# A change to a kernel

A Trainium2 kernel in raw Bass. Each change is traced through the code before it is run; then its result is given, and at the end why.

## The inputs

From the reference program:

~~~python
D_MODEL = 1024
BATCH = 1
SEQ = 1024
DEPTH = 1
EPS = 1e-6
RWKV_HEADS = 8
RWKV_HEAD_DIM = 64
D_RWKV = RWKV_HEADS * RWKV_HEAD_DIM
DECAY_LORA = 64
AAA_LORA = 64
GATE_LORA = 128
LN_X_EPS = 64e-5
MLA_HEADS = 8
QK_NOPE_DIM = 64
QK_ROPE_DIM = 32
QK_HEAD_DIM = QK_NOPE_DIM + QK_ROPE_DIM
V_HEAD_DIM = 64
D_MLA = MLA_HEADS * V_HEAD_DIM
Q_LORA = 256
KV_LORA = 128
ROPE_THETA = 10000.0
Q_BLOCK = 128
RWKV_COLS = 3 * D_RWKV + DECAY_LORA + AAA_LORA + GATE_LORA
MLA_COLS = Q_LORA + KV_LORA + QK_ROPE_DIM
N_BRANCHES = 2
D_IN = RWKV_COLS + MLA_COLS + N_BRANCHES * D_MODEL
D_BRANCH = 512
N_GROUPS = 4
EXPERTS_PER_GROUP = 8
N_EXPERTS = N_GROUPS * EXPERTS_PER_GROUP
TOP_K = 2
D_EXPERT = 256
kernel_name = "hybrid_rwkv7_mla_hmoe_adaln_block"
~~~

The reference program's inputs, by name, type and shape:

~~~text
x: float32 [1, 1024, 1024]
c: float32 [1, 1024]
positions: int32 [1, 1024]
w_ada: float32 [1, 1024, 6144]
b_ada: float32 [1, 6144]
g_norm_mix: float32 [1, 1024]
w_in: float32 [1, 1024, 4256]
mu_shift: float32 [1, 1792]
w0: float32 [1, 512]
w_decay_up: float32 [1, 64, 512]
a0: float32 [1, 512]
w_a_up: float32 [1, 64, 512]
w_g_up: float32 [1, 128, 512]
k_k: float32 [1, 512]
k_a: float32 [1, 512]
r_k: float32 [1, 8, 64]
ln_x_w: float32 [1, 512]
ln_x_b: float32 [1, 512]
g_q_a: float32 [1, 256]
w_uq: float32 [1, 256, 768]
g_kv_a: float32 [1, 128]
w_ukv: float32 [1, 128, 1024]
q_norm: float32 [1, 96]
k_norm: float32 [1, 96]
w_branch: float32 [1, 2, 512, 1024]
w_out: float32 [1, 1024, 1024]
g_norm_ffn: float32 [1, 1024]
w_router_group: float32 [1, 1024, 4]
b_router_group: float32 [1, 4]
w_router_expert: float32 [1, 1024, 32]
b_router_expert: float32 [1, 32]
w_e_gate: float32 [1, 32, 1024, 256]
w_e_up: float32 [1, 32, 1024, 256]
w_e_down: float32 [1, 32, 256, 1024]
~~~

## The kernel

This version passes the check below. Parts that the changes do not touch are left out, as marked.

~~~python
import math
from contextlib import ExitStack, contextmanager
import numpy as np
import concourse.bass as bass
from concourse import mybir
P = 128
D = 1024
SEQ = 1024
KD = D // P
NT = SEQ // P
EPS = 1e-6
HEADS = 8
N = 64
D_RWKV = HEADS * N
CT = D_RWKV // P
# ... lines 16 to 28 left out
CHUNK = 64
# ... lines 30 to 120 left out
def build(nc, x, c, w_ada, b_ada, g_norm_mix, g_norm_ffn, w_decay_up, w_a_up, w_g_up, g_q_a, w_uq, g_kv_a,
# ... lines 122 to 132 left out
    with ctx:
        def sb(st, name, shape, dt=f32):
# ... lines 135 to 162 left out
        ps = ctx.enter_context(nc.psum_tensor("ps", [P, 8, 512], f32))
# ... lines 164 to 180 left out
        def C(name):
            a, b = CONST[name]
            return cst[:, a:b]
# ... lines 184 to 190 left out
        class Rows:
# ... lines 192 to 201 left out
            def load_bias(self, sp):
                for j, part in enumerate(QUARTERS):
                    sp.dma_start(self.row[part], b_ada[:, self.cols(j)].broadcast_to([32, 512])).then_inc(self.b_in, 16)
# ... lines 205 to 212 left out
            def products(self, pe, k):
                if k == 0:
                    pe.wait_ge(self.rep_s, 1)
                pe.wait_ge(self.w_in[k % NW], 16 * (k // NW + 1))
                for j, part in enumerate(QUARTERS):
                    m = nc.tensor.matmul(ps[part, self.bank], self.crep[:, k], self.wbuf[:, k % NW, j],
                                         start=(k == 0), stop=(k == KD - 1))
                m.then_inc(self.mm, 1)
# ... lines 221 to 224 left out
            def store(self, sp, count):
                sp.wait_ge(self.done, count)
                for j, part in enumerate(QUARTERS):
                    sp.dma_start(mod_dram[:, self.cols(j)], self.row[part.start:part.start + 1]).then_inc(self.out, 16)
# ... lines 229 to 283 left out
        with phase() as st:
            hh = sb(st, "hh", [P, KD, SEQ], f32r)
# ... lines 286 to 304 left out
            with nc.Block() as block:
# ... lines 306 to 333 left out
                def _(act):
# ... lines 335 to 337 left out
                    def mla_out(t):
                        act.wait_ge(mla_mm, t + 1)
                        nc.scalar.activation(zm[:, t], ps[:, 4 + t % 2, 0:MLA_COLS], ACT.Copy).then_inc(mla_ev, 1)
# ... lines 341 to 349 left out
                    for t in range(NT):
# ... lines 351 to 353 left out
                        for g in range(2):
                            act.wait_ge(tr, 2 * t + g + 1)
                            ks = slice(4 * g, 4 * g + 4)
                            got = ps[:, 2 * (t % 2) + g].rearrange("p (a b) -> p a b", a=4)
                            nc.scalar.activation(stage[:, t % 2, ks], got, ACT.Copy)
                            high_part(hh[:, ks, t * P:(t + 1) * P], got).then_inc(h_hi, 1)
# ... lines 360 to 373 left out
                    def column_tile(i, b):
                        act.wait_ge(z_mm, 2 * i + (b + 1))
                        nc.scalar.activation(zT[:, bass.ds(2 * i + b, 1), 1:SEQ + 1],
                                             ps[:, 2 * b:2 * b + 2].rearrange("p a n -> p (a n)").unsqueeze(1),
                                             ACT.Copy).then_inc(z_ev, 1)
# ... lines 379 to 385 left out
                def _(dve):
# ... lines 387 to 390 left out
                    def tile_low(t):
                        dve.wait_ge(h_hi, 2 * t + 2)
                        cols = slice(t * P, (t + 1) * P)
                        low_part(hl[:, :, cols], stage[:, t % 2], hh[:, :, cols]).then_inc(h_lo, 1)
                    for half in range(2):
                        cols = slice(4 * half, 4 * half + 4)
                        dve.wait_ge(ssq, 4 * half + 4)
                        nc.vector.tensor_scalar(rs[:, cols], ss[:, cols], 1.0 / D, EPS, ALU.mult, ALU.add)\
                          .then_inc(rstd, 1)
                        dve.wait_ge(root, half + 1)
                        nc.vector.reciprocal(rs[:, cols], rs[:, cols]).then_inc(rstd, 1)
                        dve.wait_ge(rstd, 2 * half + 2)
# ... lines 403 to 435 left out
                def _(pe):
# ... lines 437 to 461 left out
                    def column_tile(b):
                        for n in range(2):
                            at = slice(n * 512, (n + 1) * 512)
# ... lines 465 to 576 left out
        with phase() as st:
# ... lines 578 to 583 left out
            nb = sb(st, "nb", [P, 2, HEADS, 2, N])
            mats = sb(st, "mats", [P, 2, HEADS, 4, CHUNK])
            off = sb(st, "off", [P, 2, 4, CHUNK])
            xx = sb(st, "xx", [P, HEADS, CHUNK])
            inverses = sb(st, "inverses", [P, 3, HEADS, CHUNK])
            wu = sb(st, "wu", [P, HEADS, 2, N])
            pt = sb(st, "pt", [P, CT, P])
            mt = sb(st, "mt", [P, 2, CT, N])
            rk = sb(st, "rk", [P, CT, P])
            S = sb(st, "S", [P, 2, CT, N])
            dg1 = sb(st, "dg1", [P, 2, CT, N])
            headrk = zT[:, WA, 0:CT * P].rearrange("p (c n) -> p c n", c=CT)
            dg = (zT[:, WA, 512:1024].rearrange("p (h c n) -> p h c n", c=CT, h=2), dg1[:])
            bk = (bd, ex[:, 1])
            ends = (ce, ex[:, 3])
            def nr(j):
                return factors[:, 0:2 + j % 2:1 + j % 2].rearrange("p a c n -> p c a n")
            def tt(j):
                return inverses[:, 0:2 + j % 2:1 + j % 2].rearrange("p a h n -> p h a n")
# ... lines 603 to 610 stand in the diff
            assert PER["off"] == 2 * NL
            def head(h):
                return h // 2, slice(64 * (h % 2), 64 * (h % 2) + 64)
            def chunks_first(ap):
# ... lines 615 to 622 stand in the diff
                return slice(j * P, (j + 1) * P), slice(j * P + 1, (j + 1) * P + 1)
            PERIODS = range(-1, NT + 1)
            def inv(j):
                return 0 <= j < NT
            def step(n):
                return 0 <= n < NT
            with nc.Block() as block:
                @block.gpsimd
                def _(pool):
                    def wait(name, j, n):
                        pool.wait_ge(sm[name], j * PER[name] + n)
# ... lines 634 to 647 left out
                    def decays(n):
                        wait("ex", n, 2)
                        if n >= 2:
                            wait("mp_ev", n - 2, 1)
                        for ch in range(2):
                            end = ex[:, 0, :, (ch + 1) * CHUNK - 1:(ch + 1) * CHUNK]
                            nc.gpsimd.tensor_tensor(dg[n % 2][:, ch], C("id64").unsqueeze(1).broadcast_to([P, CT, N]),
                                                    end.broadcast_to([P, CT, N]), ALU.mult).then_inc(sm["dg"], 1)
                    def inner_blocks(n):
                        for g in range(2):
                            hs = slice(4 * g, 4 * g + 4)
                            wait("pair_ev", n, 2 * g + 2)
                            if n >= 2:
                                wait("wu", n - 2, g + 1)
                            nc.gpsimd.tensor_tensor(tt(n)[:, hs, 1], mats[:, n % 2, hs, 0],
                                                    C("up1").unsqueeze(1).broadcast_to([P, 4, CHUNK]), ALU.mult)\
                              .then_inc(sm["t0"], 1)
                            wait("t0", n, 2 * g + 1)
                            nc.gpsimd.tensor_tensor(tt(n)[:, hs, 1], tt(n)[:, hs, 1],
                                                    C("id64").unsqueeze(1).broadcast_to([P, 4, CHUNK]), ALU.add)\
                              .then_inc(sm["t0"], 1)
                    def outer_blocks(n, l):
# ... lines 670 to 678 stand in the diff
                    prepare(0)
                    for j in PERIODS:
                        n = j + 1
                        if inv(j):
                            outer_blocks(j, 1)
                        if step(n):
                            chunk_ends(n)
                        if inv(j):
                            outer_blocks(j, 2)
                        if step(n):
# ... lines 689 to 698 left out
                def _(act):
                    def wait(name, j, n):
                        act.wait_ge(sm[name], j * PER[name] + n)
                    def exponentials(n):
                        wait("pre", n, 2)
                        if n:
                            wait("pair", n - 1, 2)
                        nc.scalar.activation(ex[:, 2:4], ex[:, 2:4], ACT.Exp, scale=DECAY).then_inc(sm["ex"], 1)
# ... lines 707 to 722 stand in the diff
                        nc.scalar.activation(S[:, 1 - ch].rearrange("p c n -> p (c n)"), ps[:, AB[ch], 0:CT * N],
                                             ACT.Copy).then_inc(sm["st_ev"], 1)
                    def token_rows(n, i, ready, count, bank, done):
                        wait(ready, n, count)
                        nc.scalar.activation(tok[:, n % 2, i].rearrange("p c n -> p (c n)"), ps[:, bank], ACT.Copy)\
                           .then_inc(sm[done], 1)
                    for j in PERIODS:
                        n, q = j + 1, j - 1
                        if inv(j):
                            first_inverse(j)
                            wait("bv", j, 1)
                            nc.scalar.activation(nb[:, j % 2, :, 1], ps[:, EB[1]].rearrange("p (h n) -> p h n", n=N),
                                                 ACT.Copy).then_inc(sm["bv_ev"], 1)
# ... lines 736 to 741 left out
                        if step(n):
                            token_rows(n, 2, "trv", 1, EB[0], "tokv")
                            wait("trn", n, 1)
                            nc.scalar.activation(nb[:, n % 2, :, 0], ps[:, EB[0]].rearrange("p (h n) -> p h n", n=N),
                                                 ACT.Copy).then_inc(sm["nb"], 1)
                            token_rows(n, 0, "trc", 1, EB[1], "tokc")
                        if inv(j):
                            half_products(j, 3)
                        if step(q):
                            state(q, 0)
                        if step(n):
                            token_rows(n, 1, "trc", 2, EB[0], "tokc")
# ... lines 754 to 769 stand in the diff
                        dve.wait_ge(sm[name], j * PER[name] + n)
                    nc.vector.memset(S[:], 0.0).then_inc(init, 1)
                    for c_ in range(CT):
                        nc.vector.tensor_scalar(headrk[:, c_], C("heads"), PC("r_k", c_), None, ALU.mult)\
                          .then_inc(init, 1)
                    def scans(n):
                        if n:
                            wait("mul", n - 1, 4)
# ... lines 778 to 789 left out
                    def row_factors(n):
# ... lines 791 to 795 left out
                        if n >= 2:
                            wait("mp_ev", n - 2, 2)
# ... lines 798 to 805 left out
                    def bonus(n):
# ... lines 807 to 809 left out
                        nc.vector.tensor_tensor(v, v,
                                                ps[:, EB[1]].rearrange("p (c n) -> p c n", c=CT), ALU.mult)\
                          .then_inc(sm["bon_ev"], 1)
                    def masks(n, g):
                        wait("pair", n, g + 1)
                        for hp in range(2):
                            nc.vector.tensor_tensor(by_parity(n)[:, hp, 2 * g:2 * g + 2],
                                                    ps[:, EB[hp]].rearrange("p (c m) -> p c m", c=2),
# ... lines 818 to 829 stand in the diff
                        both = ps[:, AB[0]:AB[1] + 1]
                        nc.vector.tensor_tensor(mt[:].rearrange("p a c n -> p a (c n)"), both[:, :, 0:CT * N],
                                                dg[q % 2].rearrange("p a c n -> p a (c n)"), ALU.add)\
                          .then_inc(sm["mp_ev"], 1)
                        nc.vector.tensor_tensor(chunks_first(pt[:]),
                                                both[:, :, CT * N:].rearrange("p a (c n) -> p a c n", c=CT),
                                                chunks_first(nr(q)[:, :, 1]), ALU.add).then_inc(sm["mp_ev"], 1)
                    scans(0)
# ... lines 838 to 866 left out
                def _(pe):
                    def wait(name, j, n):
                        pe.wait_ge(sm[name], j * PER[name] + n)
# ... lines 870 to 874 left out
                    def value_rows(n):
                        if n:
                            wait("pair_ev", n - 1, 3)
                        four_transposes(EB[0], zT[:, V0:V0 + CT, tokens_of(n)[1]], "trv")
                    def bonus(n):
                        wait("rk", n, 1)
                        if n:
                            wait("bv_ev", n - 1, 1)
# ... lines 883 to 890 left out
                    def end_rows(n, i):
                        wait("ce", n, i + 1)
                        if i:
                            wait("nb", n, 1)
# ... lines 895 to 897 left out
                    def pair_products(n, g):
                        if g == 0:
                            wait("mul", n, 4)
                            wait("tokc", n, 2)
                        else:
                            wait("pair_ev", n, 2)
                        for c_ in (2 * g, 2 * g + 1):
                            for i, src in enumerate(bk):
                                for hp in range(2):
                                    half = slice(64 * hp, 64 * hp + 64)
                                    for rows in CHROWS:
                                        at = (c_ % 2) * 4 * CHUNK + i * 2 * CHUNK
                                        m = nc.tensor.matmul(
                                            ps[rows, EB[hp], at:at + 2 * CHUNK].rearrange("p (a n) -> p a n", a=2),
                                            src[half, c_, rows], nr(n)[half, c_, :, rows], start=True, stop=True)
                        m.then_inc(sm["pair"], 1)
                    def value_sums(n):
                        wait("pair_ev", n, 4)
                        for h in range(HEADS):
                            for rows in CHROWS:
                                m = nc.tensor.matmul(ps[rows, EB[1], h * N:(h + 1) * N], mats[rows, n % 2, h, 2],
# ... lines 919 to 969 stand in the diff
                    def transitions(q):
                        wait("wu_ev", q, 2)
                        if q:
                            wait("st_ev", q - 1, 2)
                        for c_ in range(CT):
                            for ch, rows in enumerate(CHROWS):
                                for h in (2 * c_, 2 * c_ + 1):
                                    half = head(h)[1]
                                    nc.tensor.matmul(ps[half, AB[ch], c_ * N:(c_ + 1) * N], wu[rows, h, 0],
                                                     tok_rows(q, 0, h)[rows], start=True, stop=True)
                        for c_ in range(CT):
                            for ch, rows in enumerate(CHROWS):
                                for h in (2 * c_, 2 * c_ + 1):
                                    half = head(h)[1]
# ... lines 984 to 1005 stand in the diff
                        for c_ in range(CT):
                            at = slice(c_ * N, (c_ + 1) * N)
                            for ch, rows in enumerate(CHROWS):
                                for h in (2 * c_, 2 * c_ + 1):
                                    half = head(h)[1]
                                    if part == 0:
                                        nc.tensor.matmul(ps[half, AB[ch], at], tok_rows(q, 0, h)[rows], wu[rows, h, 1],
                                                         start=(c_ == 0), stop=False, skip_group_check=True)
                                    else:
                                        m = nc.tensor.matmul(ps[half, AB[ch], at], tok_rows(q, 1, h)[rows],
                                                             tok_rows(q, 2, h)[rows], start=False, stop=False,
                                                             skip_group_check=True)
                        if part:
                            m.then_inc(sm["si"], 1)
                    def state(q, ch):
                        if ch:
                            wait("st_ev", q, 1)
                        else:
                            wait("si", q, 1)
                        for h in range(HEADS):
                            c_, half = head(h)
# ... lines 1027 to 1042 stand in the diff
                            first_inverse(j)
                        if step(q):
                            transitions(q)
                        if inv(j):
                            half_products(j, 0)
                        if step(q):
                            inner_outputs(q, 0)
                        if inv(j):
                            products(j, 0)
                        if step(q):
# ... lines 1053 to 1066 left out
                        if inv(j):
                            products(j, 2)
                        if step(n):
                            key_rows(n)
                            end_rows(n, 0)
                        if inv(j):
                            half_products(j, 3)
                        if step(q):
                            state(q, 0)
                        if step(n):
                            end_rows(n, 1)
                        if inv(j):
# ... lines 1079 to 1095 stand in the diff
                            value_sums(n)
        kst.close()
        with phase() as st:
            wg = sb(st, "wg", [P, D_RWKV])
            yc = sb(st, "yc", [P, NT, D_RWKV])
            sq = sb(st, "sq4", [P, 2, D_RWKV])
            mean = sb(st, "mean", [P, NT * HEADS])
            var = sb(st, "var", [P, NT * HEADS])
            part = sb(st, "part", [P, 2, CT, P])
# ... lines 1105 to 1222 left out
        with ExitStack() as st5:
            qkT = sb(st5, "qkT", [P, QK, SEQ])
            vv = sb(st5, "vv", [P, NT, HEADS, N])
            with phase() as st:
# ... lines 1227 to 1251 left out
                with nc.Block() as block:
# ... lines 1253 to 1268 left out
                    def _(pool):
# ... lines 1270 to 1276 left out
                        def rope_keys(t):
                            if t >= QB:
                                pool.wait_ge(trq, 4 * (t - QB + 1))
                            nc.gpsimd.tensor_copy(
                                qk[:, t % QB, HEADS:, N:QKD],
                                zm[:, t, Q_LORA + KV_LORA:].unsqueeze(1).broadcast_to([P, HEADS, ROPE])).then_inc(pe_ev, 1)
# ... lines 1283 to 1290 left out
                    def _(act):
# ... lines 1292 to 1305 left out
                        def latents_out(t):
                            act.wait_ge(trl, t + 1)
                            nc.scalar.activation(znT[:, t % 2].rearrange("p a n -> p (a n)"), ps[:, t % 2, 0:3 * P],
                                                 ACT.Copy).then_inc(trl_ev, 1)
                        def queries_out(t):
# ... lines 1311 to 1313 left out
                            nc.scalar.activation(qk[:, t % QB, 0:HEADS].rearrange("p (a h) n -> p a (h n)", a=2),
                                                 ps[:, 2:4, 0:4 * QKD], ACT.Copy).then_inc(q_ev, 1)
# ... lines 1316 to 1321 left out
                        def values_out(t):
                            kv = ps[:, 4:6].rearrange("p a n -> p (a n)").rearrange("p (h n) -> p h n", n=P)
                            nc.scalar.activation(vv[:, t], kv[:, :, N:P], ACT.Copy).then_inc(v_ev, 1)
# ... lines 1325 to 1345 left out
                    def _(dve):
# ... lines 1347 to 1379 left out
                        def keys_out(t):
# ... lines 1381 to 1384 left out
                            nc.vector.tensor_copy(qk[:, t % QB, HEADS:, 0:N], kv[:, :, 0:N]).then_inc(k_ev, 1)
# ... lines 1386 to 1473 left out
            with phase() as st:
# ... lines 1475 to 1486 left out
                with nc.Block() as block:
# ... lines 1488 to 1495 left out
                    def _(pe):
                        def scores(n):
# ... lines 1498 to 1506 left out
                            at = (i % 4) * P
                            o = ps[:, bank + i // 4, at:at + P]
                            nc.tensor.matmul(o, q, kT_[:, i * P:(i + 1) * P], start=True, stop=False)
                            nc.tensor.matmul(o, C("ident"), C("causal"), start=False, stop=True).then_inc(s_mm, 1)
# ... lines 1511 to 1549 left out
                    def _(act):
                        for n, (h, i) in enumerate(items):
# ... lines 1552 to 1558 left out
                            if i >= 4:
# ... lines 1560 to 1562 left out
                                nc.scalar.activation(pT[:, n % 2, 4:i + 1].rearrange("p k n -> p (k n)"),
                                                     ps[:, 5, 0:(i - 3) * P], ACT.Copy).then_inc(tp_a, 1)
# ... lines 1565 to 1603 left out
        with phase() as st:
# ... lines 1605 to 1612 left out
            hh, hl = hs[:, 0], hs[:, 1]
# ... lines 1614 to 1628 left out
            with nc.Block() as block:
# ... lines 1630 to 1651 left out
                def _(pe):
                    def gate_tile(i, br, first):
# ... lines 1654 to 1656 left out
                        for k in range(KD):
# ... lines 1658 to 1660 left out
                            for n in range(2):
                                at = slice(n * 512, (n + 1) * 512)
# ... lines 1663 to 1670 left out
                    def branch_tile(i, b, first):
                        pe.wait_ge(w_lo, 2 * i + (b + 1 + N_GATES))
                        for br, mov in enumerate(((yh, yl), (vh, v_lo7))):
# ... lines 1674 to 1679 left out
                            for n in range(2):
                                at = slice(n * 512, (n + 1) * 512)
# ... lines 1682 to 1692 left out
                    for t in range(NT):
# ... lines 1694 to 1696 left out
                        for k in range(KD):
# ... lines 1698 to 1700 left out
                            for n in range(2):
                                at = slice(n * 512, (n + 1) * 512)
# ... lines 1703 to 1706 left out
                def _(act):
# ... lines 1708 to 1711 left out
                    for j in range(KD // PIECE):
                        rows = slice(PIECE * j, PIECE * (j + 1))
                        act.wait_ge(h_in[j], 16)
                        high_part(hh[:, rows], hraw[:, 1, rows]).then_inc(h_hi, 1)
# ... lines 1716 to 1751 left out
                def _(dve):
# ... lines 1753 to 1756 left out
                    for j in range(KD // PIECE):
                        rows = slice(PIECE * j, PIECE * (j + 1))
                        dve.wait_ge(h_hi, j + 1)
                        low_part(hl[:, rows], hraw[:, 1, rows], hh[:, rows]).then_inc(h_lo, 1)
# ... lines 1761 to 1811 left out
        with phase() as st:
# ... lines 1813 to 1841 left out
            with nc.Block() as block:
# ... lines 1843 to 1872 left out
                def _(act):
# ... lines 1874 to 1879 left out
                    for t in range(NT):
                        for g in range(2):
# ... lines 1882 to 1884 left out
                            nc.scalar.activation(h2T[:, t % 2, 4 * g:4 * g + 4].rearrange("p a b -> p (a b)"),
                                                 ps[:, 2 * (t % 2) + g], ACT.Copy).then_inc(tr_ev, 1)
# ... lines 1887 to 1977 left out
                def _(pe):
# ... lines 1979 to 2001 left out
                    nc.tensor.matmul(ps[:, 6, 0:NT * NE], C("before"), sel, start=True, stop=True)
                    nc.tensor.matmul(ps[:, 7, 0:NT * NE], C("ones"), sel, start=True, stop=True).then_inc(mm8, 1)
        xst.close()
        with phase() as st:
# ... lines 2006 to 2015 left out
            gt_in, xt_s, xt_ev, gmm, sg_s, hid_mid, hid_s, ht, ht_ev, dmm, y_ev, stored, listed = sems(
# ... lines 2017 to 2023 left out
            GB = (2, 3, 5)
            def steps(eng):
                return eng.value_load(table[0:1, NBLK + 1:NBLK + 2], min_val=1, max_val=NBLK // B)
            with nc.Block() as block:
# ... lines 2028 to 2059 left out
                def _(pe):
# ... lines 2061 to 2063 left out
                    def row_transposes(m, b, count):
# ... lines 2065 to 2067 left out
                        for g in range(2):
                            for j in range(4):
                                last = nc.tensor.transpose(ps[:, g, j * P:(j + 1) * P], rows[:, 4 * g + j], C("ident"))
                            last.then_inc(xt_s, 1)
                    def hidden_transposes(i, b):
# ... lines 2073 to 2076 left out
                        for k in range(2):
                            last = nc.tensor.transpose(ps[:, 4, k * P:(k + 1) * P], hrows[:, k], C("ident"))
                        last.then_inc(ht, 1)
                    def gate_up(i, b, ks):
# ... lines 2081 to 2085 left out
                        for k in ks:
                            last = nc.tensor.matmul(ps[:, GB[b]], xT[:, b, k], gu[:, b, :, k],
                                                    start=(k == 0), stop=(k == KD - 1))
                        if KD - 1 in ks:
                            last.then_inc(gmm, 1)
                    def down(i, b, c_):
# ... lines 2092 to 2095 left out
                        pe.wait_ge(y_ev, 2 * m + (c_ - 1 + FREE))
                        for k in range(2):
                            last = nc.tensor.matmul(ps[:, 6 + c_], hidT[:, b, k], dn[:, b, k, c_ * 512:(c_ + 1) * 512],
# ... lines 2099 to 2190 left out
            rows = sb(st, "rows", [P, 2 * NT, D])
# ... lines 2192 to 2236 left out
~~~

## The check

Each version is built for the chip and then run in the instruction-level simulator with its race detector on. The run must end, and the outputs must be finite and agree with the reference within bounds. A version can fail by a data race, a semaphore race, a deadlock, NaN or inf, wrong values, a read of memory that it has not written, or a refusal by the build. The simulator fills memory that was never written with NaN and refuses most reads of bytes that still belong to an earlier tile.

## Change 1, to the kernel above

~~~diff
--- before.py
+++ after.py
@@ -603,8 +603,9 @@
             def tok_rows(j, i, h):
                 return tok[:, j % 2, i, h // 2, 64 * (h % 2):64 * (h % 2) + 64]
             PER = dict(cum=4, pre=2, ex=3, rk=1, mul=4, ce=2, dg=2, trv=1, bon=1, trn=1, trc=2, tokv=1, bon_ev=1,
-                       nb=1, tokc=2, pair=2, pair_ev=4, bv=1, bv_ev=1, t0=4, t0_mm=2, t0_ev=2, off=10, x=10, x_ev=10,
-                       t=10, t_ev=10, wu=2, wu_ev=2, yi=1, si=1, mp=1, mp_ev=2, st=2, st_ev=2, y=1, y_ev=1)
+                       nb=1, tokc=2, pair=2, pair_ev=4, bv=1, bv_ev=1, t0=4, t0_mm=1, t0_ev=2, off=10, x=5, x_ev=10,
+                       t=4, t_ev=8, u=5, u_ev=6, wu=2, wu_ev=2, si=1, mp=1, mp_ev=2, st=2, st_ev=2, yd=1, y=1,
+                       y_ev=1)
             sm = {n: sem(st, "r_" + n) for n in PER}
             init = sem(st, "r_init")
             NL = len(LEVELS)
@@ -615,8 +616,12 @@
                 return ap.rearrange("p c (h n) -> p h c n", n=CHUNK)
             def chunks(ap):
                 return ap.rearrange("p c (h n) -> p (c h) n", n=CHUNK)
-            IB, AB, YB, EB = (0, 1), (2, 3), (4, 5), (6, 7)
+            IB, UB, AB, YB, EB = (0, 1), 2, (3, 4), 5, (6, 7)
             CHROWS = (slice(0, CHUNK), slice(CHUNK, P))
+            def lie(h, ch):
+                return CHROWS[ch ^ (h % 2)]
+            def of_parity(ap, hp):
+                return ap.rearrange("p (c two) n -> p two c n", two=2)[:, hp]
             def by_parity(j):
                 return mats[:, j % 2].rearrange("p (c two) k n -> p two c (k n)", two=2)
             def tokens_of(j):
@@ -670,9 +675,9 @@
                         a = CONST["offt"][0] + l * CHUNK
                         for g in range(2):
                             if l:
-                                wait("x", n, 2 * (l - 1) + g + 1)
+                                wait("x", n, l)
                             elif n:
-                                wait("x", n - 1, 2 * (NL - 1) + g + 1)
+                                wait("x", n - 1, NL)
                             nc.gpsimd.tensor_tensor(off[:, g], mats[:, n % 2, 4 * g:4 * g + 4, 0],
                                                     cst[:, a:a + CHUNK].unsqueeze(1).broadcast_to([P, 4, CHUNK]), ALU.mult)\
                               .then_inc(sm["off"], 1)
@@ -707,16 +712,15 @@
                         nc.scalar.activation(ex[:, 0], cum[:], ACT.Exp, scale=DECAY).then_inc(sm["ex"], 1)
                         nc.scalar.activation(ex[:, 1], cum[:], ACT.Exp, scale=-DECAY).then_inc(sm["ex"], 1)
                     def first_inverse(j):
-                        for g in range(2):
-                            wait("t0_mm", j, g + 1)
-                            nc.scalar.activation(tt(j)[:, 4 * g:4 * g + 4, 0],
-                                                 ps[:, IB[g], 0:4 * CHUNK].rearrange("p (h n) -> p h n", n=CHUNK),
-                                                 ACT.Copy).then_inc(sm["t0_ev"], 1)
+                        wait("t0_mm", j, 1)
+                        nc.scalar.activation(tt(j)[:, :, 0], ps[:, UB].rearrange("p (h n) -> p h n", n=CHUNK), ACT.Copy)                           .then_inc(sm["t0_ev"], 1)
+                        nc.scalar.activation(of_parity(tt(j)[:, :, 1], 1),
+                                             ps[:, IB[1], 0:4 * CHUNK].rearrange("p (h n) -> p h n", n=CHUNK), ACT.Copy)                           .then_inc(sm["t0_ev"], 1)
                     def half_products(j, l):
-                        for g in range(2):
-                            wait("x", j, 2 * l + g + 1)
-                            nc.scalar.activation(xx[:, 4 * g:4 * g + 4],
-                                                 ps[:, IB[g], 0:4 * CHUNK].rearrange("p (h n) -> p h n", n=CHUNK),
+                        wait("x", j, l + 1)
+                        for hp in range(2):
+                            nc.scalar.activation(of_parity(xx[:], hp),
+                                                 ps[:, IB[hp], 0:4 * CHUNK].rearrange("p (h n) -> p h n", n=CHUNK),
                                                  ACT.Copy).then_inc(sm["x_ev"], 1)
                     def state(q, ch):
                         wait("st", q, ch + 1)
@@ -754,16 +758,16 @@
                         if inv(j):
                             half_products(j, 4)
                         if step(q):
-                            state(q, 1)
                             wait("y", q, 1)
                             nc.scalar.activation(yrow[:, q].rearrange("p (c h n) -> p h c n", c=CT, n=N),
-                                                 ps[:, YB[0]:YB[1] + 1, 0:CT * N].rearrange("p h (c n) -> p h c n", c=CT),
+                                                 ps[:, YB].rearrange("p (h c n) -> p h c n", h=2, c=CT),
                                                  ACT.Copy).then_inc(sm["y_ev"], 1)
+                            state(q, 1)
                         if inv(j):
                             for g in range(2):
                                 wait("wu", j, g + 1)
                                 nc.scalar.activation(wu[:, 4 * g:4 * g + 4].rearrange("p h a n -> p (h a n)"),
-                                                     ps[:, IB[g]], ACT.Copy).then_inc(sm["wu_ev"], 1)
+                                                     ps[:, (UB, IB[0])[g]], ACT.Copy).then_inc(sm["wu_ev"], 1)
                 @block.vector
                 def _(dve):
                     def wait(name, j, n):
@@ -818,12 +822,21 @@
                                                     C("mask4").unsqueeze(1).broadcast_to([P, 2, 4 * CHUNK]),
                                                     ALU.mult).then_inc(sm["pair_ev"], 1)
                     def inverse(j, l):
-                        for g in range(2):
-                            wait("t", j, 2 * l + g + 1)
-                            ks = slice(0, 2) if l < NL - 1 else slice(1, 2)
-                            now = tt(j)[:, 4 * g:4 * g + 4, ks]
-                            add = ps[:, IB[g]].rearrange("p (h a n) -> p h a n", h=4, a=2)[:, :, ks]
-                            nc.vector.tensor_tensor(now, now, add, ALU.add).then_inc(sm["t_ev"], 1)
+                        if l < NL - 1:
+                            wait("t", j, l + 1)
+                            for hp in range(2):
+                                now = of_parity(tt(j)[:, :, 0], hp)
+                                nc.vector.tensor_tensor(now, now, ps[:, IB[hp], 0:4 * CHUNK]
+                                                        .rearrange("p (h n) -> p h n", n=CHUNK), ALU.add)                                  .then_inc(sm["t_ev"], 1)
+                            wait("u", j, l + 1)
+                            now = tt(j)[:, :, 1]
+                            nc.vector.tensor_tensor(now, now, ps[:, UB].rearrange("p (h n) -> p h n", n=CHUNK), ALU.add)                              .then_inc(sm["u_ev"], 1)
+                        else:
+                            wait("u", j, NL)
+                            last = [ps[:, b, 0:4 * CHUNK].rearrange("p (h n) -> p h n", n=CHUNK) for b in IB]
+                            now = of_parity(tt(j)[:, :, 1], 0)
+                            nc.vector.tensor_tensor(now, now, last[0], ALU.add).then_inc(sm["u_ev"], 1)
+                            nc.vector.tensor_copy(of_parity(tt(j)[:, :, 1], 1), last[1]).then_inc(sm["u_ev"], 1)
                     def transitions(q):
                         wait("mp", q, 1)
                         wait("dg", q, 2)
@@ -919,51 +932,63 @@
                                                      tok_rows(n, 2, h)[rows], start=True, stop=True)
                         m.then_inc(sm["bv"], 1)
                     def first_inverse(j):
-                        for g in range(2):
-                            wait("t0", j, 2 * g + 2)
-                            if j:
-                                wait("wu_ev", j - 1, g + 1)
-                            for h in range(4):
-                                for rows in CHROWS:
-                                    m = nc.tensor.matmul(ps[rows, IB[g], h * CHUNK:(h + 1) * CHUNK],
-                                                         tt(j)[rows, 4 * g + h, 1], C("id64")[rows],
+                        wait("t0", j, 4)
+                        if j:
+                            wait("wu_ev", j - 1, 2)
+                            wait("u_ev", j - 1, 6)
+                        for h in range(HEADS):
+                            for rows in CHROWS:
+                                nc.tensor.matmul(ps[rows, UB, h * CHUNK:(h + 1) * CHUNK], tt(j)[rows, h, 1],
+                                                 C("id64")[rows], start=True, stop=True)
+                            if h % 2:
+                                for ch, rows in enumerate(CHROWS):
+                                    m = nc.tensor.matmul(ps[lie(h, ch), IB[1], h // 2 * CHUNK:(h // 2 + 1) * CHUNK],
+                                                         C("id64")[rows], tt(j)[rows, h, 1], start=True, stop=True)
+                        m.then_inc(sm["t0_mm"], 1)
+                    def half_products(j, l):
+                        if l == 0:
+                            wait("t0_ev", j, 2)
+                        else:
+                            wait("t_ev", j, 2 * l)
+                        wait("off", j, 2 * l + 2)
+                        for h in range(HEADS):
+                            for ch, rows in enumerate(CHROWS):
+                                m = nc.tensor.matmul(ps[lie(h, ch), IB[h % 2], h // 2 * CHUNK:(h // 2 + 1) * CHUNK],
+                                                     off[rows, h // 4, h % 4], tt(j)[rows, h, 0], start=True, stop=True)
+                        m.then_inc(sm["x"], 1)
+                    def products(j, l):
+                        wait("x_ev", j, 2 * l + 2)
+                        if l:
+                            wait("u_ev", j, l)
+                        if l < NL - 1:
+                            for h in range(HEADS):
+                                for ch, rows in enumerate(CHROWS):
+                                    at = lie(h, ch)
+                                    m = nc.tensor.matmul(ps[rows, IB[h % 2], h // 2 * CHUNK:(h // 2 + 1) * CHUNK],
+                                                         tt(j)[at, h, 1], xx[at, h], start=True, stop=True)
+                            m.then_inc(sm["t"], 1)
+                            for h in range(HEADS):
+                                for at in CHROWS:
+                                    m = nc.tensor.matmul(ps[at, UB, h * CHUNK:(h + 1) * CHUNK], xx[at, h], tt(j)[at, h, 1],
                                                          start=True, stop=True)
-                            m.then_inc(sm["t0_mm"], 1)
-                    def half_products(j, l):
-                        for g in range(2):
-                            if l == 0:
-                                wait("t0_ev", j, g + 1)
-                            else:
-                                wait("t_ev", j, 2 * (l - 1) + g + 1)
-                            wait("off", j, 2 * l + g + 1)
-                            for h in range(4):
-                                for rows in CHROWS:
-                                    m = nc.tensor.matmul(ps[rows, IB[g], h * CHUNK:(h + 1) * CHUNK],
-                                                         off[rows, g, h], tt(j)[rows, 4 * g + h, 0],
-                                                         start=True, stop=True)
-                            m.then_inc(sm["x"], 1)
-                    def products(j, l):
-                        for g in range(2):
-                            wait("x_ev", j, 2 * l + g + 1)
-                            for h in range(4):
-                                o = ps[:, IB[g], h * 2 * CHUNK:(h + 1) * 2 * CHUNK]
-                                hh = 4 * g + h
-                                if l < NL - 1:
-                                    for rows in CHROWS:
-                                        nc.tensor.matmul(o[rows, 0:CHUNK], tt(j)[rows, hh, 1], xx[rows, hh],
-                                                         start=True, stop=True)
-                                for rows in CHROWS:
-                                    m = nc.tensor.matmul(o[rows, CHUNK:], xx[rows, hh], tt(j)[rows, hh, 1],
-                                                         start=True, stop=True)
-                            m.then_inc(sm["t"], 1)
+                        else:
+                            for h in range(HEADS):
+                                for ch, rows in enumerate(CHROWS):
+                                    at = lie(h, ch)
+                                    o = ps[rows, IB[h % 2], h // 2 * CHUNK:(h // 2 + 1) * CHUNK]
+                                    m = nc.tensor.matmul(o, xx[at, h], tt(j)[at, h, 1], start=True, stop=(h % 2 == 0))
+                                    if h % 2:
+                                        m = nc.tensor.matmul(o, C("id64")[at], tt(j)[at, h, 1], start=False, stop=True)
+                        m.then_inc(sm["u"], 1)
                     def solved(j):
                         wait("nb", j, 1)
                         wait("bv_ev", j, 1)
+                        wait("u_ev", j, 6)
                         for g in range(2):
-                            wait("t_ev", j, 2 * (NL - 1) + g + 1)
                             for h in range(4):
                                 for rows in CHROWS:
-                                    m = nc.tensor.matmul(ps[rows, IB[g], h * P:(h + 1) * P], tt(j)[rows, 4 * g + h, 1],
+                                    m = nc.tensor.matmul(ps[rows, (UB, IB[0])[g], h * P:(h + 1) * P],
+                                                         tt(j)[rows, 4 * g + h, 1],
                                                          nb[rows, j % 2, 4 * g + h].rearrange("p a n -> p (a n)"),
                                                          start=True, stop=True)
                             m.then_inc(sm["wu"], 1)
@@ -984,22 +1009,22 @@
                                     m = nc.tensor.matmul(ps[half, AB[ch], CT * N + c_ * CHUNK:CT * N + (c_ + 1) * CHUNK],
                                                          wu[rows, h, 0], mats[rows, q % 2, h, 1], start=True, stop=True)
                         m.then_inc(sm["mp"], 1)
+                    def out_cols(h):
+                        at = (h % 2 * CT + h // 2) * N
+                        return slice(at, at + N)
                     def inner_outputs(q, part):
                         if part == 0 and q:
                             wait("y_ev", q - 1, 1)
                         for h in range(HEADS):
                             c_ = h // 2
-                            at = slice(c_ * N, (c_ + 1) * N)
+                            at = out_cols(h)
                             for rows in CHROWS:
                                 if part == 0:
-                                    nc.tensor.matmul(ps[rows, YB[h % 2], at], mats[rows, q % 2, h, 1], wu[rows, h, 1],
-                                                     start=(c_ == 0), stop=False, skip_group_check=True)
+                                    nc.tensor.matmul(ps[rows, YB, at], mats[rows, q % 2, h, 1], wu[rows, h, 1],
+                                                     start=(h == 0), stop=False, skip_group_check=True)
                                 else:
-                                    m = nc.tensor.matmul(ps[rows, YB[h % 2], at], mats[rows, q % 2, h, 3],
-                                                         tok_rows(q, 2, h)[rows], start=False, stop=False,
-                                                         skip_group_check=True)
-                        if part:
-                            m.then_inc(sm["yi"], 1)
+                                    nc.tensor.matmul(ps[rows, YB, at], mats[rows, q % 2, h, 3], tok_rows(q, 2, h)[rows],
+                                                     start=False, stop=False, skip_group_check=True)
                     def state_inputs(q, part):
                         if part == 0:
                             wait("mp_ev", q, 2)
@@ -1027,16 +1052,19 @@
                             m = nc.tensor.matmul(ps[half, AB[ch], c_ * N:(c_ + 1) * N], mt[half, ch, c_], S[half, ch, c_],
                                                  start=False, stop=(c_ == CT - 1), skip_group_check=True)
                         m.then_inc(sm["st"], 1)
-                    def state_outputs(q, ch):
-                        rows = CHROWS[ch]
-                        if ch == 0:
-                            wait("yi", q, 1)
-                        for h in range(HEADS):
-                            c_, half = head(h)
-                            m = nc.tensor.matmul(ps[rows, YB[h % 2], c_ * N:(c_ + 1) * N], pt[half, c_, rows],
-                                                 S[half, ch, c_], start=False, stop=(c_ == CT - 1), skip_group_check=True)
-                        if ch:
-                            m.then_inc(sm["y"], 1)
+                    def state_outputs(q):
+                        wait("st_ev", q, 1)
+                        for swap in range(2):
+                            if swap:
+                                wait("yd", q, 1)
+                            for c_ in range(CT):
+                                for hp in range(2):
+                                    ch = hp ^ swap
+                                    rows, half = CHROWS[ch], CHROWS[hp]
+                                    m = nc.tensor.matmul(ps[rows, YB, out_cols(2 * c_ + hp)], pt[half, c_, rows],
+                                                         S[half, ch, c_], start=False, stop=(c_ == CT - 1 and swap == 1),
+                                                         skip_group_check=True)
+                            m.then_inc(sm[("yd", "y")[swap]], 1)
                     for j in PERIODS:
                         n, q = j + 1, j - 1
                         if inv(j):
@@ -1079,17 +1107,15 @@
                             products(j, 3)
                         if step(n):
                             pair_products(n, 0)
+                        if inv(j):
+                            half_products(j, 4)
                         if step(q):
-                            state_outputs(q, 0)
+                            state_outputs(q)
                             state(q, 1)
-                        if inv(j):
-                            half_products(j, 4)
                         if step(n):
                             pair_products(n, 1)
                         if inv(j):
                             products(j, 4)
-                        if step(q):
-                            state_outputs(q, 1)
                         if inv(j):
                             solved(j)
                         if step(n):
~~~

### Trace

1. Hunks in order.
 - PER: `t0_mm` 2→1, `x` 10→5, `t` 10→4, `t_ev` 10→8; `u=5`, `u_ev=6`, `yd=1` are new; `yi` is gone.
 - Banks: IB (0,1), UB 2, AB (3,4), YB 5, EB (6,7); helpers `lie` and `of_parity`.
 - Pool `outer_blocks`: new waits on `x`.
 - Act: `first_inverse`, `half_products`, the y copy before `state(q, 1)`, and wu read from banks 2 and 0.
 - DVE `inverse`: split into a t part and a u part.
 - PE: `first_inverse`, `half_products`, `products`, `solved`, `inner_outputs`, `state_outputs`, and the period order.

2. Counts, with NL = 5 from `assert PER["off"] == 2 * NL`.
 - `x`: one per half_products, 5. `x_ev`: 2 each, 10.
 - `t`: only for l<4, 4. `t_ev`: 2 each, 8.
 - `u`: the final `m.then_inc(sm["u"], 1)` is outside the if, so 5. `u_ev`: 4 + 2 = 6.
 - `t0_mm` 1; `t0_ev` 2 (UB copy, odd copy); `yd` 1; `y` 1.
 All match PER, so the offset `j * PER[name]` holds at j=0, 3 and 7. Two more semaphores net is small against the 256 on the core, of which some are reserved.

3. Do the layouts agree for odd heads? `lie(h, ch)` is the natural half for even h and the other half for odd h. For h=1, ch=0:
 - first_inverse puts `id64.T @ tt1[0:64]` at partitions 64:128 of bank 1, columns 0:64. Act copies it to odd heads of `tt(j)[:, :, 1]`; UB gives a natural transposed copy in slot 0.
 - half_products reads `off[rows]` and `tt0[rows]`, both natural, and writes the swapped half; xx stays swapped.
 - T part: `tt1[at]`, `xx[at]`, output on `rows`: back to natural, added to tt0.
 - U part: `xx[at]`, `tt1[at]`, output on `at`: swapped, added to swapped tt1.
 - l=4: output on `rows`, `xx.T@tt1`, and for odd h `id64[at]` adds tt1 itself; DVE copies instead of adding. The result is natural, which `solved` needs beside `nb[rows]`.
 The index `h//2*CHUNK` in bank `IB[h%2]` matches `of_parity(…, hp)`, heads hp, 2+hp, 4+hp, 6+hp. The algebra is that of the removed code.

4. Does accumulation at l=4 survive the flags? In bank 1 each odd head does start=True, then start=False to the same columns and partitions at once. The next head's start clears bits only after that pair. The two halves are different quadrants. Even heads add on DVE. Closed.

5. Do two row tiles meet in one bank × quadrant? The Trainium skill's PSUM page says such writes collide, and that row tiles are not held apart by hardware.
 - UB: first_inverse rows→rows, U at→at, solved g=0 rows→rows: always diagonal.
 - Bank 0: even heads and solved g=1: diagonal.
 - Bank 1: first_inverse, half_products, T and the last level, odd heads only: always crossed, so quadrants 0-1 always come from row half 1.
 - YB: inner_outputs diagonal, swap 0 `ch = hp` diagonal, swap 1 crossed. Between them stands `wait("yd", q, 1)`, on the last swap-0 matmul; matmuls complete in program order. The next diagonal write waits `y_ev` of q-1.
 - AB: row half ch in transitions and state_inputs, diagonal in state. `wait("si", q, 1)` separates them for ch=0; for ch=1 `st_ev` 1 implies it. The next transitions wait `st_ev` of q-1, count 2.
 The removed `yi` wait guarded a crossed write immediately after the inner ones; swap 0 no longer crosses.

6. PSUM reuse between engines, j=0, l=0 first.
 - products(0) writes UB; its last reader is Act with t0_ev 1. `wait("x_ev", 0, 2)` follows half_products, which waited t0_ev 2.
 - After `t` reaches 1, DVE reads banks 0 and 1 while PE writes UB: other banks.
 - half_products(1) waits t_ev 2, then writes banks 0 and 1 while DVE may read UB.
 - products(1) waits u_ev 1 before UB. Middle l=2: t_ev 4, x_ev 6, u_ev 2. Last l=4: t_ev 8, x_ev 10, u_ev 4.
 - solved waits u_ev 6 before UB and bank 0. Act reads UB after wu 1 while PE writes bank 0.
 - first_inverse(1) waits wu_ev 2 and u_ev 6 of j=0: UB, bank 0 and bank 1 are all free.
 Every access pair is ordered or in different banks.

7. SBUF hazards. Is xx overwritten while the U matmuls read it? Act's next write waits x l+2, signalled behind those matmuls on PE. Is tt0, shared by all j, overwritten early? Act's write waits `t0_mm`, behind half_products(j-1, 4) and u_ev 6. tt1 changes on DVE only after `u`, behind both T and U readers; the DVE t part touches tt0 only. The DVE's own successive read-modify-writes are joined through PE: products(l) waits u_ev l, half_products(l) waits t_ev 2l. Pool's tt1 reuse still waits `wu` of n-2. Pool overwrites `off` for level l after x = l, that is half_products(l-1) complete; for l=0, x of n-1 = 5. half_products waits off 2l+2, both groups.

8. State outputs. swap 0 reads S[:,0] on half 0 and S[:,1] on half 1; `wait("st_ev", q, 1)` covers the S[:,1] copy. S[:,0] comes from `st_ev` 2 of q-1, or from the memset at q=0, which state(0,0) already reads; its init wait is not among the printed lines. Act's rewrite of S[:,0] waits `st` 2, issued after state_outputs. pt is ready through mp_ev 2 in state_inputs, and DVE's next pt write waits `mp` of the next q. Each head meets both chunks: ch=hp, then ch=1-hp.

9. YB flags. Eight heads × 64 columns fill one bank. start only at h=0, on each half, clears its quadrants; h=1..7 find clear bits and overwrite; part 1 and the outputs add. stop falls on c_=3 of swap 1, once per half. The read `p (h c n)` matches `(h % 2 * CT + h // 2) * N`. The Trainium skill says `last_mm` has no observable effect.

10. Deadlock through the new order? PE: products 3, pair(n,0), half 4, state_outputs, state 1, pair(n,1), products 4, solved. Act: half 3, state 0, token row 1, half 4, y, state 1, wu. pair(n,0) needs token row 1, already after state 0; half 4 needs t_ev 8, from inverse 3, whose t and u both come before pair(n,0). The y copy needs only st_ev 1 and yd. products 4 needs x_ev 10, before y on Act. The last period, j=8, keeps only the q parts, in the same order. DVE's period order is left out, but its wait targets keep their place on PE.

11. Operands: every matmul pair starts on the same half (64 partitions); DVE takes one PSUM input per instruction; the fp32 copy out of PSUM is legal. Pool touches no PSUM.

12. No fault found. The riskiest new access is swap 1 of state_outputs into bank 5 with crossed row tiles, closed by `wait("yd", q, 1)`; next is the swapped odd layout, closed by the `id64[at]` product returning it to `rows`. Remaining doubt lies in left-out lines that may use the renumbered semaphores. The forecast is a pass.

Verdict before the run: it passes the check (chance of passing: 88 in 100).

### Result

The version passed the check.

## Why change 1 passed

A near version deadlocked:

~~~text
DeadlockException: Deadlock detected!
simulate(): machine quiescent with 23 timeline(s) still parked — deadlock:
  core 0 I-1337: parked on SemWait { wait: SyncWait { sync_type: semaphore, id: 206, ant_name: Some("r_x"), wait_mode: sem_ge_imm, wait_value: Some(7), wait_reg: None }, receive_overhead_ns: 35 }
  core 0 I-1647: parked on SemWait { wait: SyncWait { sync_type: semaphore, id: 206, ant_name: Some("r_x"), wait_mode: sem_ge_imm, wait_value: Some(7), wait_reg: None }, receive_overhead_ns: 8 }
[cut]
~~~

From that version to this one:

~~~diff
--- before.py
+++ after.py
@@ -605,5 +605,5 @@
             PER = dict(cum=4, pre=2, ex=3, rk=1, mul=4, ce=2, dg=2, trv=1, bon=1, trn=1, trc=2, tokv=1, bon_ev=1,
                        nb=1, tokc=2, pair=2, pair_ev=4, bv=1, bv_ev=1, t0=4, t0_mm=1, t0_ev=2, off=10, x=5, x_ev=10,
-                       t=5, t_ev=8, u=5, u_ev=6, wu=2, wu_ev=2, si=1, mp=1, mp_ev=2, st=2, st_ev=2, yd=1, y=1,
+                       t=4, t_ev=8, u=5, u_ev=6, wu=2, wu_ev=2, si=1, mp=1, mp_ev=2, st=2, st_ev=2, yd=1, y=1,
                        y_ev=1)
             sm = {n: sem(st, "r_" + n) for n in PER}
~~~

The code's rule decides the case: each wait targets `j * PER[name] + n`, so `PER[name]` must equal the increments made in one period. The easiest break is the new split of the old `t` into `t` and `u`. In `products`, `m.then_inc(sm["t"], 1)` stands under `if l < NL - 1`, so it runs 4 times with `NL` 5. `m.then_inc(sm["u"], 1)` stands outside, so it runs 5 times. `t=4` and `u=5` match.

The near version had `t=5`. Period 0 still works, with targets 1 to 4. In period 1 `inverse(1, 0)` waits for 5 + 1 = 6, while four increments plus the one from `products(1, 0)` give 5. The vector queue parks and `t_ev` stays at 8. `half_products(1, 1)` on PE needs 8 + 2 = 10, so `r_x` stays at 5 + 1 = 6.

The message shows two waits on `r_x` for 7. They are likely Act's `half_products(1, 1)` and Pool's `wait("x", n, l)` with n = 1, l = 2, since both ask for 5 + 2. The missing `t` wait itself is not among the uncut lines.

The crossed writes into bank 5 are held back by `wait("yd", q, 1)`. A version without that wait was not run.

On a chip. No chip run of this version is shown, and a pass in the simulator leaves that open.

The trace in hindsight. The forecast was right. Step 2 decided it: it counted `t` as one per level for l<4, hence 4, and `u` as 5 because its increment is outside the if. Steps 6 and 10 carried those counts into the waits. Step 8 left the init wait to unprinted lines, step 10 did the same with DVE's period order, and step 12 named left-out uses of the renumbered semaphores; the pass settles these doubts for the simulator only.

To carry over. When a change splits one semaphore's increments between two names, recount the increments per period under each branch and compare them with that name's `PER` entry, then test the first wait of period 1, because period 0 has offset zero and hides a wrong entry.
